# Startup of the input projection: order of the head loads, and the point at which the row norm of x is loaded and computed

A Trainium2 kernel in Tile, reviewed for correctness before it was run.

## The reference

~~~python
import math
import jax, jax.numpy as jnp
from jax import lax
import numpy as np
D_MODEL = 2048
BATCH = 1
SEQ = 256
DEPTH = 1
HEAD_DIM = 64
ATTN_WIDTH = D_MODEL // 2
N_Q_HEADS = ATTN_WIDTH // HEAD_DIM
N_KV_HEADS = N_Q_HEADS // 4
GQA_GROUP = N_Q_HEADS // N_KV_HEADS
N_BRANCH = 3
CMP_LEN = 32
CMP_STRIDE = 16
CMP_OVERLAP = CMP_LEN // CMP_STRIDE
SLC_LEN = 64
SLC_TOPK = 16
WINDOW = 512
Q_BLOCK = 64
CONV_CHANNELS = D_MODEL - ATTN_WIDTH
CONV_TAPS = 31
D_MIX = ATTN_WIDTH + CONV_CHANNELS
D_FF = ((8 * D_MODEL // 3 + 255) // 256) * 256
FFN_CONV_TAPS = 3
N_BUCKETS = 32
MAX_DISTANCE = 128
NORM_EPS = 1e-6
NEG_INF = -1e30
Q_COLS = ATTN_WIDTH
KV_COLS = N_BRANCH * 2 * N_KV_HEADS * HEAD_DIM
GATE_COLS = N_BRANCH * N_Q_HEADS
CONV_IN_COLS = 2 * CONV_CHANNELS
IN_COLS = Q_COLS + KV_COLS + GATE_COLS + CONV_IN_COLS
kernel_name = "hymba_nsa_conformer_convffn"
def rms_norm(x, g):
    xf = x.astype(jnp.float32)
    y = xf * lax.rsqrt(jnp.mean(xf * xf, axis=-1, keepdims=True) + NORM_EPS)
    return (y * g.astype(jnp.float32)).astype(x.dtype)
def layer_norm(x, g, b):
    xf = x.astype(jnp.float32)
    mu = jnp.mean(xf, axis=-1, keepdims=True)
    xc = xf - mu
    var = jnp.mean(xc * xc, axis=-1, keepdims=True)
    y = xc * lax.rsqrt(var + NORM_EPS) * g.astype(jnp.float32) + b.astype(jnp.float32)
    return y.astype(x.dtype)
def t5_bucket(dist):
    n = jnp.maximum(dist, 0)
    max_exact = N_BUCKETS // 2
    nf = jnp.maximum(n, 1).astype(jnp.float32)
    large = max_exact + (jnp.log(nf / max_exact) / math.log(MAX_DISTANCE / max_exact)
                         * (N_BUCKETS - max_exact)).astype(jnp.int32)
    large = jnp.minimum(large, N_BUCKETS - 1)
    return jnp.where(n < max_exact, n, large)
def masked_softmax(s, mask):
    s = jnp.where(mask, s.astype(jnp.float32), NEG_INF)
    p = jax.nn.softmax(s, axis=-1)
    return jnp.where(mask, p, 0.0)
def causal_depthwise_conv(x, w, b):
    taps, c = w.shape
    y = lax.conv_general_dilated(x, w[:, None, :].astype(x.dtype), window_strides=(1,),
                                 padding=[(taps - 1, 0)],
                                 dimension_numbers=('NWC', 'WIO', 'NWC'),
                                 feature_group_count=c)
    return y + b.astype(x.dtype)
def compress_tokens(tok, pos, w1, w2):
    b, t, h, d = tok.shape
    n_chunk = t // CMP_STRIDE
    n_cmp = n_chunk - CMP_OVERLAP + 1
    chunks = tok.reshape(b, n_chunk, CMP_STRIDE, h, d)
    blocks = jnp.concatenate([chunks[:, o:o + n_cmp] for o in range(CMP_OVERLAP)], axis=2)
    blocks = blocks + pos[None, None, :, None, :].astype(tok.dtype)
    flat = blocks.transpose(0, 1, 3, 2, 4).reshape(b, n_cmp, h, CMP_LEN * d)
    return jax.nn.silu(flat @ w1) @ w2
def nsa_attention(q, kv, gates, rel_bias, cmp_pos, cmp_w1, cmp_w2):
    b, t_len, hkv, g, dh = q.shape
    scale = HEAD_DIM ** -0.5
    k_cmp = compress_tokens(kv[:, :, 0, 0], cmp_pos[0], cmp_w1[0], cmp_w2[0])
    v_cmp = compress_tokens(kv[:, :, 0, 1], cmp_pos[1], cmp_w1[1], cmp_w2[1])
    n_cmp = k_cmp.shape[1]
    n_slc = t_len // SLC_LEN
    k_sel = min(SLC_TOPK, n_slc)
    k_slc = kv[:, :, 1, 0].reshape(b, n_slc, SLC_LEN, hkv, dh).transpose(0, 3, 1, 2, 4)
    v_slc = kv[:, :, 1, 1].reshape(b, n_slc, SLC_LEN, hkv, dh).transpose(0, 3, 1, 2, 4)
    pad = ((0, 0), (WINDOW, 0), (0, 0), (0, 0))
    k_win = jnp.pad(kv[:, :, 2, 0], pad)
    v_win = jnp.pad(kv[:, :, 2, 1], pad)
    ci_ = jnp.arange(n_cmp)[:, None]
    sj_ = jnp.arange(n_slc)[None, :]
    sel_map = ((ci_ * CMP_STRIDE < (sj_ + 1) * SLC_LEN) &
               (ci_ * CMP_STRIDE + CMP_LEN > sj_ * SLC_LEN)).astype(jnp.float32)
    cmp_end = jnp.arange(n_cmp, dtype=jnp.int32) * CMP_STRIDE + CMP_LEN - 1
    blk_ids = jnp.arange(n_slc, dtype=jnp.int32)[None, :]
    tab_t = rel_bias.reshape(N_BUCKETS, hkv, g).transpose(1, 0, 2)
    h_ar = jnp.arange(hkv)[None, :, None, None, None]
    gather_blocks = jax.vmap(jax.vmap(lambda blk, ii: blk[ii]))
    n_chunks = t_len // Q_BLOCK
    q_ch = q.reshape(b, n_chunks, Q_BLOCK, hkv, g, dh).transpose(1, 0, 3, 2, 4, 5)
    g_ch = gates.reshape(b, n_chunks, Q_BLOCK, hkv, g, N_BRANCH).transpose(1, 0, 3, 2, 4, 5)
    def chunk_fn(args):
        ci, qc, gc = args
        t = ci * Q_BLOCK + jnp.arange(Q_BLOCK, dtype=jnp.int32)
        qs = qc * scale
        s_cmp = jnp.einsum('bhqgd,bnhd->bhqgn', qs, k_cmp).astype(jnp.float32)
        bias_c = rel_bias[t5_bucket(t[:, None] - cmp_end[None, :])]
        bias_c = bias_c.reshape(Q_BLOCK, n_cmp, hkv, g).transpose(2, 0, 3, 1)
        valid_c = (cmp_end[None, :] <= t[:, None])[None, None, :, None, :]
        p_cmp = masked_softmax(s_cmp + bias_c.astype(jnp.float32), valid_c)
        o_cmp = jnp.einsum('bhqgn,bnhd->bhqgd', p_cmp.astype(v_cmp.dtype), v_cmp)
        imp = jnp.einsum('bhqgn,nj->bhqj', p_cmp, sel_map)
        cur = (t // SLC_LEN)[:, None]
        forced = (blk_ids == 0) | (blk_ids == cur) | (blk_ids == cur - 1)
        causal_blk = blk_ids * SLC_LEN <= t[:, None]
        imp = jnp.where(forced, jnp.inf, imp)
        imp = jnp.where(causal_blk, imp, -jnp.inf)
        _, idx = lax.top_k(imp, k_sel)
        kg = gather_blocks(k_slc, idx)
        vg = gather_blocks(v_slc, idx)
        pos = idx[..., None] * SLC_LEN + jnp.arange(SLC_LEN, dtype=jnp.int32)
        dist_s = t[None, None, :, None, None] - pos
        bias_s = jnp.moveaxis(tab_t[h_ar, t5_bucket(dist_s)], -1, 3)
        s_sel = jnp.einsum('bhqgd,bhqkld->bhqgkl', qs, kg).astype(jnp.float32)
        s_sel = (s_sel + bias_s.astype(jnp.float32)).reshape(b, hkv, Q_BLOCK, g, k_sel * SLC_LEN)
        valid_s = (dist_s >= 0).reshape(b, hkv, Q_BLOCK, 1, k_sel * SLC_LEN)
        p_sel = masked_softmax(s_sel, valid_s).reshape(b, hkv, Q_BLOCK, g, k_sel, SLC_LEN)
        o_sel = jnp.einsum('bhqgkl,bhqkld->bhqgd', p_sel.astype(vg.dtype), vg)
        kw = lax.dynamic_slice_in_dim(k_win, ci * Q_BLOCK, Q_BLOCK + WINDOW, axis=1)
        vw = lax.dynamic_slice_in_dim(v_win, ci * Q_BLOCK, Q_BLOCK + WINDOW, axis=1)
        kpos = ci * Q_BLOCK - WINDOW + jnp.arange(Q_BLOCK + WINDOW, dtype=jnp.int32)
        dist_w = t[:, None] - kpos[None, :]
        valid_w = ((dist_w >= 0) & (dist_w < WINDOW) & (kpos[None, :] >= 0))[None, None, :, None, :]
        bias_w = rel_bias[t5_bucket(dist_w)].reshape(Q_BLOCK, Q_BLOCK + WINDOW, hkv, g).transpose(2, 0, 3, 1)
        s_win = jnp.einsum('bhqgd,bshd->bhqgs', qs, kw).astype(jnp.float32)
        p_win = masked_softmax(s_win + bias_w.astype(jnp.float32), valid_w)
        o_win = jnp.einsum('bhqgs,bshd->bhqgd', p_win.astype(vw.dtype), vw)
        return gc[..., 0:1] * o_cmp + gc[..., 1:2] * o_sel + gc[..., 2:3] * o_win
    out = lax.map(chunk_fn, (jnp.arange(n_chunks, dtype=jnp.int32), q_ch, g_ch))
    out = out.transpose(1, 0, 3, 2, 4, 5)
    return out.reshape(b, t_len, ATTN_WIDTH)
def conformer_conv(h2, conv_w, conv_b, ln_g, ln_b):
    a, gate = jnp.split(h2, 2, axis=-1)
    u = a * jax.nn.sigmoid(gate)
    u = causal_depthwise_conv(u, conv_w, conv_b)
    u = layer_norm(u, ln_g, ln_b)
    return jax.nn.silu(u)
def conv_glu_ffn(h, w_up, cw, cb, w_down):
    u = causal_depthwise_conv(h @ w_up, cw, cb)
    a, gate = jnp.split(u, 2, axis=-1)
    return (jax.nn.silu(gate) * a) @ w_down
def setup_inputs(seed: int = 0) -> dict:
    key = jax.random.key(seed)
    ks = jax.random.split(key, 18)
    f32 = jnp.float32
    nrm = lambda k, shape, s: jax.random.normal(k, shape, f32) * s
    return {
        "x": nrm(ks[0], (BATCH, SEQ, D_MODEL), 1.0),
        "rel_bias": nrm(ks[1], (N_BUCKETS, N_Q_HEADS), 0.5),
        "mix_norm_g": 1.0 + nrm(ks[2], (DEPTH, D_MODEL), 0.02),
        "w_in": nrm(ks[3], (DEPTH, D_MODEL, IN_COLS), D_MODEL ** -0.5),
        "cmp_pos": nrm(ks[4], (DEPTH, 2, CMP_LEN, HEAD_DIM), 0.1),
        "cmp_w1": nrm(ks[5], (DEPTH, 2, CMP_LEN * HEAD_DIM, HEAD_DIM), (CMP_LEN * HEAD_DIM) ** -0.5),
        "cmp_w2": nrm(ks[6], (DEPTH, 2, HEAD_DIM, HEAD_DIM), HEAD_DIM ** -0.5),
        "conv_w": nrm(ks[7], (DEPTH, CONV_TAPS, CONV_CHANNELS), CONV_TAPS ** -0.5),
        "conv_b": nrm(ks[8], (DEPTH, CONV_CHANNELS), 0.01),
        "conv_ln_g": 1.0 + nrm(ks[9], (DEPTH, CONV_CHANNELS), 0.02),
        "conv_ln_b": nrm(ks[10], (DEPTH, CONV_CHANNELS), 0.01),
        "w_out": nrm(ks[11], (DEPTH, D_MIX, D_MODEL), D_MIX ** -0.5),
        "ffn_norm_g": 1.0 + nrm(ks[12], (DEPTH, D_MODEL), 0.02),
        "w_up": nrm(ks[13], (DEPTH, D_MODEL, 2 * D_FF), D_MODEL ** -0.5),
        "ffn_conv_w": nrm(ks[14], (DEPTH, FFN_CONV_TAPS, 2 * D_FF), FFN_CONV_TAPS ** -0.5),
        "ffn_conv_b": nrm(ks[15], (DEPTH, 2 * D_FF), 0.01),
        "w_down": nrm(ks[16], (DEPTH, D_FF, D_MODEL), D_FF ** -0.5),
        "final_norm_g": 1.0 + nrm(ks[17], (D_MODEL,), 0.02),
    }
def reference(x, rel_bias, mix_norm_g, w_in, cmp_pos, cmp_w1, cmp_w2, conv_w, conv_b,
              conv_ln_g, conv_ln_b, w_out, ffn_norm_g, w_up, ffn_conv_w, ffn_conv_b,
              w_down, final_norm_g):
    b, t_len, _ = x.shape
    splits = [Q_COLS, Q_COLS + KV_COLS, Q_COLS + KV_COLS + GATE_COLS]
    for l in range(DEPTH):
        h = rms_norm(x, mix_norm_g[l])
        proj = h @ w_in[l]
        q, kv, gate_logits, conv_in = jnp.split(proj, splits, axis=-1)
        q = q.reshape(b, t_len, N_KV_HEADS, GQA_GROUP, HEAD_DIM)
        kv = kv.reshape(b, t_len, N_BRANCH, 2, N_KV_HEADS, HEAD_DIM)
        gates = jax.nn.sigmoid(gate_logits).reshape(b, t_len, N_KV_HEADS, GQA_GROUP, N_BRANCH)
        attn = nsa_attention(q, kv, gates, rel_bias, cmp_pos[l], cmp_w1[l], cmp_w2[l])
        conv = conformer_conv(conv_in, conv_w[l], conv_b[l], conv_ln_g[l], conv_ln_b[l])
        x = x + jnp.concatenate([attn, conv], axis=-1) @ w_out[l]
        h = rms_norm(x, ffn_norm_g[l])
        x = x + conv_glu_ffn(h, w_up[l], ffn_conv_w[l], ffn_conv_b[l], w_down[l])
    return rms_norm(x, final_norm_g)
_drawn_inputs = setup_inputs
def setup_inputs(seed=0):
    import zlib
    import numpy as np
    out = dict(_drawn_inputs(seed))
    spreads = {}
    factors = {'mix_norm_g': 5.15,
     'conv_b': 19.758,
     'conv_ln_g': 18.777,
     'conv_ln_b': 38.337,
     'ffn_norm_g': 4.195,
     'ffn_conv_b': 21.42,
     'final_norm_g': 22.551,
     'cmp_pos': 3.05}
    for name, (base, spread) in spreads.items():
        noise = np.random.default_rng([zlib.crc32(name.encode()), seed]).standard_normal(out[name].shape)
        drawn = base * np.exp(spread * noise) if base else spread * noise
        out[name] = __import__('jax').numpy.asarray(drawn.astype(out[name].dtype))
    for name, factor in factors.items():
        out[name] = (out[name] * factor).astype(out[name].dtype)
    return out
~~~

## The kernel before

This version passed the check below.

Parts that the change does not touch are left out, as marked.

~~~python
import math
from contextlib import ExitStack
import numpy as np
import concourse.bass as bass
import concourse.tile as tile
from concourse import mybir
from concourse._compat import with_exitstack
from concourse.masks import make_identity
F32 = mybir.dt.float32
F32R = mybir.dt.float32r
AF = mybir.ActivationFunctionType
OP = mybir.AluOpType
PSUM = bass.MemoryType.PSUM
P = 128
T = 256
D = 2048
KD = D // P
HD = 64
NCONV = 1024
TAPS = 31
FF = 5632
NFT = FF // P
NCMP = 15
NC0 = 7
EPS = 1e-6
BIG = 1e30
OUT_ORDER = ((0, 0), (1, 0), (2, 0), (0, 1), (1, 1), (2, 1), (3, 0), (3, 1), (0, 2), (0, 3), (1, 2), (1, 3),
             (2, 2), (2, 3), (3, 2), (3, 3))
OUT_K = [(b, i) for b in "ac" for i in range(8)]
CW = 2048
POOLED = (5, 32)
SLOT = {(0, 0): 0, (1, 1): 1, (1, 0): 2, (0, 1): 3}
KINDS = ("DDDDSSDSSSDSSDSSSDSSDD",
         "DDSDSSDSSSDSSDSSSDSSDD")
SPAIRS = [p for p in range(22) if "S" in KINDS[0][p] + KINDS[1][p]]
CUTS = ((0, 1), (1, 2), (2, 4), (4, 5), (5, 6), (6, 8), (8, 10), (10, 12), (12, 14), (14, 16))
THIRD = {1: (0, 2), 2: (2, 4), 4: (4, 6), 5: (6, 8), 9: (8, 16)}
EARLY = 4
def head_of_slot(s):
    i, r = divmod(s, 2)
    return (i // 4) * 8 + r * 4 + i % 4
@with_exitstack
def hybrid_trunk(ctx: ExitStack, tc: tile.TileContext, a: dict, out: bass.AP):
    nc = tc.nc
    consts = ctx.enter_context(tc.tile_pool(name="consts", bufs=1))
    wpool = ctx.enter_context(tc.tile_pool(name="w", bufs=3))
    psum = ctx.enter_context(tc.tile_pool(name="ps", bufs=1, space=PSUM))
    bank = [psum.tile([P, 512], F32, name=f"bank{i}") for i in range(8)]
    UP_BANKS = bank[2:] + bank[:2]
    ctx.enter_context(tc.manual_schedule())
    chunks = []
    chunks += [None, None]
    for n in range(22):
        chunks.append((a["w_t"][n], CW))
    for kh in range(2):
        chunks.append((a["w_v"][kh], CW))
    for kq in range(4):
        chunks.append((a["w_vg"][kq], 4 * 304))
# ... lines 59 to 68 left out
            chunks.append((a["w_d"][h, k2], CW))
    down0 = len(chunks) - NFT
    kinds = {down0 + i: k for i, k in enumerate(KINDS[0] + KINDS[1])}
    NR, NB, LA = 3, 3, 2
    st = {"dma": 3, "split": 3, "use": 0}
    raws, parts, pieces = {}, {}, []
    late, lows, late_pool, far_sums = [], [], [], {}
    clock = {"pe": 0.0, "dve": 0.0}
    def w_dma():
        c = st["dma"]
        if c >= len(chunks):
            return
        st["dma"] += 1
        src, n = chunks[c]
        if c in kinds and c - down0 > 3 and (c - down0) % 4 == 3:
            raws[c] = late_pool[0].tile([P, CW], F32, name="wraw4", bufs=1)
        else:
            raws[c] = wpool.tile([P, CW], F32, name="wraw", bufs=NR)
        if c in far_sums:
            n = 1536
            nc.sync.dma_start(raws[c][:, n:], far_sums[c])
        nc.sync.dma_start(raws[c][:, :n], src[:, :n])
    def w_pump(count=99):
        for _ in range(min(count, len(pieces))):
            pieces.pop(0)()
    def sub_split(hi, lo, src):
        nc.scalar.activation(hi, src, AF.Copy)
        return lambda: nc.vector.tensor_sub(lo, src, hi.bitcast(F32))
    def down_split(c):
        for f in lows[:]:
            f()
        lows.clear()
        raw = raws.pop(c)
        if (c - down0) % 4 == 3:
            h = late_pool[0].tile([P, CW], F32R, name="wh4", bufs=1)
            l = late_pool[0].tile([P, CW], F32R, name="wl4", bufs=1)
        else:
            h = wpool.tile([P, CW], F32R, name="wh", bufs=NB)
            l = wpool.tile([P, CW], F32R, name="wl", bufs=NB)
        if kinds[c] == "D":
            parts[c] = (h, l)
            sub_split(h, l, raw)()
            for _ in range(2 if c == down0 + 4 else 1):
                w_dma()
            return
        xh = mixp.tile([P, CW], F32R, name="xh", tag="xt", bufs=4)
        xl = mixp.tile([P, CW], F32R, name="xl", tag="xt", bufs=4)
        parts[c] = (h, l, xh, xl)
        x = late_pool[0].tile([P, 1536], F32, name="sums", bufs=1)
# ... lines 118 to 122 left out
        raw_low()
        for _ in range(2 if c == down0 + 4 else 1):
            w_dma()
        lows.append(sub_split(xh[:, :1536], xl[:, :1536], x))
    def w_split(cuts):
# ... lines 128 to 133 left out
        n = chunks[c][1]
        raw = raws.pop(c)
        h = wpool.tile([P, CW], F32R, name="wh", bufs=NB)
        l = wpool.tile([P, CW], F32R, name="wl", bufs=NB)
# ... lines 138 to 141 left out
        def low(sl, last):
            (nc.gpsimd if pooled else nc.vector).tensor_sub(l[:, sl], raw[:, sl], h[:, sl].bitcast(F32))
            if not pooled:
                clock["dve"] += 0.0011 * n / cuts
            if last:
                w_dma()
        cut = [slice(i * n // cuts, (i + 1) * n // cuts) for i in range(cuts)]
        for i in range(0, cuts, 2):
            pieces.extend(lambda sl=sl: high(sl) for sl in cut[i:i + 2])
            pieces.extend(lambda sl=sl: low(sl, sl is cut[-1]) for sl in cut[i:i + 2])
    def w_next(cuts=1, ahead=LA):
# ... lines 153 to 162 left out
        if cuts == 1 or POOLED[0] <= st["split"] - 1 < POOLED[1]:
            w_pump()
        now = late[:]
        late.clear()
        if now:
            clock["dve"] = max(clock["dve"], clock["pe"])
        for f in now:
            f()
        return parts.pop(c)
    def mm3(ps, wh, wl, xh, xl, first, last):
        nc.tensor.matmul(ps, wh, xh, start=first, stop=False)
        nc.tensor.matmul(ps, wh, xl, start=False, stop=False)
        nc.tensor.matmul(ps, wl, xh, start=False, stop=last)
        clock["pe"] += 0.36
    def mm_down(ps, xh, xl, wh, wl, first, last):
        if last or ps.shape[-1] < 512:
            return mm_rows(ps, xh, xl, wh, wl, first, last)
        nc.tensor.matmul(ps, xh, wh, start=first, stop=False)
        nc.tensor.matmul(ps[:, :256], xl, wh[:, :256], start=False, stop=False)
        nc.tensor.matmul(ps, xh, wl, start=False, stop=False)
        nc.tensor.matmul(ps[:, 256:], xl, wh[:, 256:], start=False, stop=False)
        clock["pe"] += 0.7
    def mm_rows(ps, xh, xl, wh, wl, first, last):
        nc.tensor.matmul(ps, xh, wh, start=first, stop=False)
        nc.tensor.matmul(ps, xh, wl, start=False, stop=False)
        nc.tensor.matmul(ps, xl, wh, start=False, stop=last)
        clock["pe"] += 0.7
    ident = consts.tile([P, P], F32, name="ident")
    make_identity(nc, ident)
    ones = consts.tile([P, P], F32, name="ones")
    nc.vector.memset(ones, 1.0)
    inv_c = consts.tile([P, P], F32, name="inv_c")
    nc.vector.memset(inv_c, 1.0 / NCONV)
    half = consts.tile([P, 1], F32, name="half")
    nc.vector.memset(half, -0.5)
    ffn_g = consts.tile([P, KD], F32, name="ffn_g")
    def mean_of(pool, parts_, count, acc=EPS):
        for p_ in parts_:
            ms = pool.tile([P, 1], F32, name="ms", bufs=4)
# ... lines 202 to 204 left out
    def rstd_of(pool, parts_, count, acc=EPS):
        r = pool.tile([P, 1], F32, name="rstd", bufs=2)
        nc.gpsimd.tensor_tensor(r, mean_of(pool, parts_, count, acc), half, op=OP.pow)
        return r
    def norm_evac(src, k, g):
        nc.scalar.activation(xt_h[k], src, AF.Copy, scale=g[:, k:k + 1])
        nc.vector.scalar_tensor_tensor(xt_l[k], src, g[:, k:k + 1], xt_h[k].bitcast(F32),
                                       op0=OP.mult, op1=OP.subtract)
    x_rows = a["x"].rearrange("(t p) d -> p t d", p=P)
    mixp = ctx.enter_context(tc.tile_pool(name="mix", bufs=1))
    xt = [mixp.tile([P, 4, 2, T], F32R, name="xt", bufs=4) for _ in range(4)]
    xt_h, xt_l = [[xt[k // 4][:, k % 4, i] for k in range(KD)] for i in range(2)]
    rB = mixp.tile([P, T], F32, name="rB")
    with ExitStack() as mx:
        ap = mx.enter_context(tc.tile_pool(name="ap", bufs=1))
        wk = mx.enter_context(tc.tile_pool(name="wk", bufs=2))
        oh = ap.tile([33, 512], F32, name="oh", tag="oh")
        rbn = ap.tile([33, 16], F32, name="rbn")
        cw = ap.tile([P, 8, TAPS + 3], F32, name="cw")
        w1 = ap.tile([P, 16, 2, HD], F32, name="w1", tag="w1")
        w2 = ap.tile([P, HD], F32, name="w2")
        def load_small():
            nc.sync.dma_start(oh, a["onehot"])
            nc.sync.dma_start(rbn[:32], a["rel_slots"])
            nc.sync.dma_start(cw, a["conv_vecs"])
        ha = mixp.tile([P, KD + 8 * 512], F32, name="ha", tag="x2")
        raw2 = wpool.tile([P, CW], F32, name="wraw", bufs=NR)
        hb4 = [ap.tile([P, 4 * 512], F32, name=f"hb{i}", tag=tg) for i, tg in enumerate(("mah", "mal"))]
        mix_g = ha[:, :KD]
        heads, at = [], KD
        for n, (lo, hi) in enumerate(CUTS):
            w = 512 * (hi - lo)
            tile_, c0 = (ha, at) if hi <= 8 else (hb4[lo // 4 - 2], lo % 4 * 512)
            d0 = 0 if n == 0 else c0
            nc.sync.dma_start(tile_[:, d0:c0 + w], a["head"][:, at - c0 + d0:at + w])
            heads.append([tile_[:, c0 + i * w // 4:c0 + j * w // 4] for i, j in ((0, 2), (2, 3), (3, 4))])
            at += w
            if n in THIRD:
                sl = slice(*[k * P for k in THIRD[n]])
                nc.sync.dma_start(raw2[:, sl], a["w_t"][0, :, sl])
        w_dma()
        xr = [ap.tile([P, D], F32, name=f"xr{t}", tag=tg) for t, tg in enumerate(("y", "us"))]
        for t in range(2):
            nc.sync.dma_start(xr[t], x_rows[:, t])
        w_dma()
        load_small()
        nc.scalar.dma_start(ffn_g, a["vecs"][:, :KD])
        warm = wk.tile([P, 2], F32, name="rv", bufs=1)
        nc.scalar.activation(warm, ones[:, :2], AF.Sigmoid)
        for _ in range(10):
            nc.tensor.matmul(bank[0][:, :P], ones, ones, start=True, stop=True)
        for c in range(3):
            parts[c] = (wpool.tile([P, CW], F32R, name="wh", bufs=NB), wpool.tile([P, CW], F32R, name="wl", bufs=NB))
        def head_split(c, sl, raw):
            h, l = parts[c]
            nc.scalar.activation(h[:, sl], raw, AF.Copy)
            nc.vector.tensor_sub(l[:, sl], raw, h[:, sl].bitcast(F32))
        def x_high(xk, k):
            nc.scalar.activation(xt_h[k], xk, AF.Copy, scale=mix_g[:, k:k + 1])
        def x_low(xk, k):
            nc.vector.scalar_tensor_tensor(xt_l[k], xk, mix_g[:, k:k + 1], xt_h[k].bitcast(F32),
                                           op0=OP.mult, op1=OP.subtract)
        for n, ((lo, hi), (xc, *wc)) in enumerate(zip(CUTS, heads)):
            xs = [(xc[:, (k - lo) * T:(k - lo + 1) * T], k) for k in range(lo, hi)]
            sl = slice(lo * P, hi * P)
            if n < EARLY:
                h, l = parts[0]
# ... lines 272 to 277 left out
                head_split(1, sl, wc[1])
            else:
                for xk in xs:
                    x_high(*xk)
                    x_low(*xk)
                for c, raw in enumerate(wc):
                    head_split(c, sl, raw)
            if n in THIRD:
                sl = slice(*[k * P for k in THIRD[n]])
                head_split(2, sl, raw2[:, sl])
        ssq = ap.tile([P, 2, 2], F32, name="ssq")
        rc = ap.tile([P, 2], F32, name="rc")
        xdg = ap.tile([P, 2, P], F32, name="xdg", tag="kT")
        sq = ap.tile([P, D], mybir.dt.bfloat16, name="sq", tag="tok")
        sqd = ap.tile([P, D // 2], mybir.dt.bfloat16, name="sqd", tag="vt")
        def x_rstd():
            for t, i in ((0, 0), (0, 1), (1, 0)):
                sl = slice(i * 1024, (i + 1) * 1024)
                nc.scalar.activation(sq[:, sl], xr[t][:, sl], AF.Square, accum_out=ssq[:, t, i:i + 1])
            for t in range(2):
                ms = mean_of(wk, [ssq[:, t, i:i + 1] for i in range(2)], D)
                nc.gpsimd.tensor_tensor(rc[:, t:t + 1], ms, half, op=OP.pow)
                if t == 0:
                    nc.vector.tensor_tensor_reduce(out=sqd, in0=xr[1][:, 1024:], in1=xr[1][:, 1024:], scale=1.0,
                                                   scalar=0.0, op0=OP.mult, op1=OP.add, accum_out=ssq[:, 1, 1:2])
                nc.vector.tensor_scalar_mul(xdg[:, t], ident, rc[:, t:t + 1])
        def x_spread():
            for t in range(2):
                nc.tensor.matmul(bank[7][:, t * P:(t + 1) * P], ones, xdg[:, t], start=True, stop=True)
# ... lines 307 to 311 left out
        scratch = nc.dram_tensor("rel_scratch", (16, 384), F32, kind="Internal").ap()
        CU0 = P - 32
        alive = ap.tile([P, 1], F32, name="alive")
        wb = mixp.tile([P, 16, T], F32, name="wb", tag="x2")
# ... lines 316 to 318 left out
        def tab_rel():
            pr = bank[4]
            nc.tensor.matmul(pr[:16, :384], rbn, oh[:, P:], start=True, stop=True)
            rtab = wk.tile([16, 384], F32, name="rtab", tag="e", bufs=6)
# ... lines 323 to 327 left out
        ma_h = ap.tile([P, 8, T], F32R, name="ma_h", tag="mah")
        ma_l = ap.tile([P, 8, T], F32R, name="ma_l", tag="mal")
        side, steps, conf, conf2, turn = [], [], [], [], {"n": 0}
        behind = []
        cbst = {"q": 0, "done": 0, "glu": False}
        def fill(lead):
            while side and clock["dve"] < clock["pe"] + lead:
                q = side[turn["n"] % min(2, len(side))]
                turn["n"] += 1
                q.pop(0)()
                if not q:
                    side.remove(q)
                clock["dve"] += 0.4
            if not side:
                clock["dve"] = max(clock["dve"], clock["pe"])
        def step(count=1, force=False, at=1):
            for _ in range(count):
                if conf and (force or not conf[0][0] or clock["pe"] > cf["at"] + conf[0][0]) and (at in (1, 2) or len(conf[0]) == 3):
                    cost, f = conf.pop(0)[1:3]
                    clock["dve"] = max(clock["dve"], clock["pe"]) + cost
                    cf["at"] = clock["dve"]
                    f()
                if steps:
                    clock["dve"] += 0.15 if cbst["glu"] else 0.05
                    steps.pop(0)()
        def hook(i, ticks={}):
            if i in ticks:
                for _ in range(ticks[i]):
                    attn_tick()
            due, first = behind[:], not side
            behind.clear()
            for f in due if first else ():
                f()
            w_pump(1)
            step(at=i)
            fill(1.0 if i in ticks else 0.8 if cbst["q"] else 2.0)
            for f in () if first else due:
                f()
            if not side and cbst["glu"] and "b" not in cf:
                conf_steps()
        def tile_chunk(ps, ticks={}):
# ... lines 369 to 374 left out
        PADT = TAPS - 1 + T
        y = ap.tile([P, 8, T], F32, name="y", tag="y")
        free = [bank[6][:, :T], bank[7][:, :T]]
        cf = {}
        def taps(j):
            acc = []
            def first():
                acc.append(free.pop(0))
                nc.scalar.activation(acc[0], us[:, j, TAPS - 1:], AF.Identity,
                                     scale=cw[:, j, TAPS - 1:TAPS], bias=cw[:, j, TAPS:TAPS + 1])
            def tap(k):
                last = k == TAPS - 2
                nc.vector.scalar_tensor_tensor(y[:, j] if last else acc[0], us[:, j, k:k + T], cw[:, j, k:k + 1], acc[0],
                                               op0=OP.mult, op1=OP.add)
                if last:
                    free.append(acc[0])
                    y_sum(j)
            def y_sum(j):
# ... lines 393 to 396 left out
                out = bank[7][:, T:] if cf["n"] < 8 else wk.tile([P, T], F32, name="ys", tag="sg")
                nc.vector.tensor_add(out, cf["y"], y[:, j])
                cf["y"] = out
                clock["dve"] += 0.4
            side.append([first] + [lambda k=k: tap(k) for k in range(TAPS - 1)])
        steps.extend([lambda: None] * 19 + [tab_neg] + [lambda: None] * 6 + [tab_rel, lambda: None, tab_load]
                     + [lambda: None] * 6 + [load_cmp])
        def glu_gate(gb):
            sg = wk.tile([P, T], F32, name="sg")
            nc.vector.tensor_mul(sg, gb, rB)
            nc.scalar.activation(sg, sg, AF.Sigmoid)
            clock["dve"] += 0.4
            return sg
        def glu(j, ab, sg):
            nc.vector.tensor_mul(ab, ab, rB)
            nc.vector.tensor_mul(us[:, j, TAPS - 1:], ab, sg)
            clock["dve"] += 0.8
            taps(j)
        for j in range(8):
            gb, ab = [b[:, :T] for b in bank[2 * (j if j < 3 else (j + 1) % 2):][:2]]
            if j == 0:
                st["use"] = 3
                ps3 = gb, ab, bank[2][:, :T]
                for n, cut in enumerate(CUTS):
                    if n < EARLY:
                        for c, i, j in ((0, 0, 0), (0, 1, 0), (1, 0, 0), (0, 0, 1), (1, 0, 1), (1, 1, 0)):
                            for k in range(*cut):
                                nc.tensor.matmul(ps3[c], parts[c][i][:, k * P:(k + 1) * P], (xt_h, xt_l)[j][k],
                                                 start=k + i + j == 0, stop=False)
                                clock["pe"] += 0.12
                    for c, (lo, hi) in ((0, cut), (1, cut), (2, THIRD.get(n, (0, 0)))):
                        wh, wl = parts[c]
                        for k in range(lo, hi) if c == 2 or n >= EARLY else ():
                            sl = slice(k * P, (k + 1) * P)
                            mm3(ps3[c], wh[:, sl], wl[:, sl], xt_h[k], xt_l[k], k == 0, k == KD - 1)
                for c in range(3):
                    parts.pop(c)
                w_split(2)
                w_pump()
                x_rstd()
                w_split(2)
                w_pump()
                first = gb, ab
                continue
            if j > 1:
                tile_chunk(gb)
            if j == 1:
                tok = ap.tile([P, 2, 5, P], F32, name="tok", tag="tok")
                nc.gpsimd.memset(tok[:, :, 4], 0.0)
                us = ap.tile([P, 8, PADT], F32, name="us", tag="us")
                nc.gpsimd.memset(us[:, :, :TAPS - 1], 0.0)
                tile_chunk(ab)
                x_spread()
                sg = [glu_gate(first[0])]
                late.append(lambda sg=sg: (glu(0, first[1], sg[0]), clock.update(dve=clock["dve"] + 1.5)))
                steps[:0] = [lambda gb=gb, ab=ab: glu(1, ab, glu_gate(gb))]
            else:
                sg = []
                late.append(lambda gb=gb, sg=sg: sg.append(glu_gate(gb)))
                tile_chunk(ab)
                late.append(lambda j=j, ab=ab, sg=sg: glu(j, ab, sg[0]))
        late.append(lambda: cbst.update(glu=True))
        def conf_sum(name, src):
            cf[name] = wk.tile([P, T], F32, name=name, tag="sg")
            nc.vector.tensor_reduce(cf[name], src.rearrange("p j t -> p t j"), axis=mybir.AxisListType.X, op=OP.add)
        def conf_mean(t):
            nc.tensor.matmul(cf["b"][:, t * P:(t + 1) * P], inv_c, cf["y"][:, t * P:(t + 1) * P], start=True, stop=True)
        def conf_var():
            for t in range(2):
                for i, name in enumerate(("s0", "s1")):
                    nc.tensor.matmul(cf["v"][:, t:t + 1], cf[name][:, t * P:(t + 1) * P], inv_c[:, :1],
                                     start=i == 0, stop=i == 1)
        def conf_diag(cols):
            cf["d"] = wk.tile([P, 2, P], F32, name="dg", tag="sg")
            for t in range(2):
                nc.vector.tensor_scalar_mul(cf["d"][:, t], ident, cols[:, t:t + 1])
        def conf_spread(t):
# ... lines 474 to 478 left out
        def conf_sq(j0):
            cf["s"] = ap.tile([P, 4, T], F32, name="s2", tag="tok")
            nc.scalar.activation(cf["s"], y[:, j0:j0 + 4], AF.Square)
        def conf_rstd():
            rv = wk.tile([P, 2], F32, name="rv", bufs=1)
# ... lines 484 to 491 left out
        def conf_split(j0):
            if j0 == 0:
                cf["o"] = (ap.tile([P, 8, T], F32R, name="mc_h", tag="us"), ap.tile([P, 8, T], F32R, name="mc_l", tag="mc_l"))
# ... lines 495 to 497 left out
        def conf_steps():
            cf["at"] = clock["dve"]
            cf["b"], cf["v"] = bank[7][:, T:], bank[6][:, 384:386]
            conf.extend((
# ... lines 502 to 509 left out
        for n in range(4):
            kv, i = divmod(n, 2)
            kb = bank[n]
            tile_chunk(kb[:, :T])
            clock["dve"] = max(clock["dve"], clock["pe"])
            for r in range(2):
                src = kb[64 * r:64 * r + 64, :T].rearrange("p (u e) -> p e u", e=2)
                for e in range(2):
                    dst = tok[64 * e:64 * e + 64, kv, 2 * i + r]
                    rbe = rB[64 * r:64 * r + 64].rearrange("p (u e) -> p e u", e=2)[:, e]
                    nc.vector.tensor_mul(dst, src[:, e], rbe)
                    clock["dve"] += 0.3
        kc = ap.tile([P, 2, 2, 16], F32, name="kc")
        nc.gpsimd.memset(kc, 0.0)
        vc_h, vc_l = [ap.tile([P, 2, 2, 2, HD], F32R, name=n) for n in ("vc_h", "vc_l")]
# ... lines 525 to 527 left out
        def cmp_in():
            for i in range(16):
                for kv in range(2):
                    nc.tensor.matmul(bank[4][64 * kv:64 * kv + 64, :75], w1[:, i, kv], tok[:, kv, :, i:i + 113:8],
                                     start=i == 0, stop=i == 15)
                clock["pe"] += 0.2
        def cmp_sig(kv):
            h = slice(64 * kv, 64 * kv + 64)
            ph = bank[4][h, :75]
            hb = wk.tile([P, 1], F32, name="hb")
            nc.vector.tensor_copy(hb[h], ph[:, 60:61])
            if kv == 0:
                cm["sgm"] = wk.tile([P, 60], F32, name="sgm", bufs=1)
# ... lines 541 to 543 left out
        def cmp_silu(kv):
            h, ph, hb, sgm = cm[kv]
            cm[kv] = hd = wk.tile([P, 4, 32], F32, name="hd", tag="q32")
# ... lines 547 to 560 left out
        def cmp_keep():
# ... lines 562 to 565 left out
            for j in range(4):
                sl = slice(32 * j, 32 * j + 32)
                src = pv[sl, :2 * HD].rearrange("p (q n) -> p q n", q=2)
                nc.scalar.activation(vc_h[sl, j // 2, :, j % 2], src, AF.Copy)
                nc.vector.tensor_sub(vc_l[sl, j // 2, :, j % 2], src, vc_h[sl, j // 2, :, j % 2].bitcast(F32))
        steps.extend((lambda: None, lambda: None, lambda: None, lambda: None, cmp_in, lambda: None, lambda: cmp_sig(0), lambda: cmp_sig(1),
                      lambda: cmp_silu(0), lambda: cmp_silu(1), lambda: None, lambda: None, lambda: None, cmp_out, lambda: None, cmp_keep))
        k_h = ap.tile([P, 2, 2, 2, T], F32R, name="k_h", tag="mc_l")
        k_l = ap.tile([P, 2, 2, 2, T], F32R, name="k_l", tag="kT")
        def k_evac(n):
            br, q = divmod(n, 2)
            k32 = bank[n][:, :T]
            nc.vector.tensor_mul(k32, k32, rB)
            clock["dve"] += 1.3
            for r in range(2):
                h, o = slice(64 * r, 64 * r + 64), slice(64 - 64 * r, 128 - 64 * r)
# ... lines 582 to 591 left out
        for n in range(4):
            tile_chunk(bank[n][:, :T])
            late.append(lambda n=n: k_evac(n))
        vt = ap.tile([P, 2, 2, 2, 2, HD], F32, name="vt")
        def v_evac(t, br, src):
            nc.scalar.activation(vt[:, t, br], src.rearrange("p (q r d) -> p q r d", q=2, r=2), AF.Copy,
                                 scale=rc[:, t:t + 1])
        gates = ap.tile([P, 3, 16, 2], F32, name="gates")
        vb = bank[0:2]
        for kh in range(2):
            wh, wl = [w.rearrange("p (k c) -> p k c", c=256) for w in w_next(2)]
            for k in range(8):
# ... lines 604 to 606 left out
                for t in range(2):
# ... lines 608 to 611 left out
                    nc.tensor.matmul(o, xt_l[kt][:, sl], wh[:, k], start=False, stop=kt == KD - 1)
                    clock["pe"] += 0.36
        late.extend(lambda t=t, src=vb[t][:, :256]: v_evac(t, 0, src) for t in range(2))
        vb = bank[2:4]
        for kq in range(4):
            wh, wl = [w[:, :4 * 304].rearrange("p (k c) -> p k c", c=304) for w in w_next(2)]
            for k in range(4):
                kt = kq * 4 + k
                hook(k)
                for t in range(2):
# ... lines 622 to 625 left out
                    nc.tensor.matmul(o, xt_l[kt][:, sl], wh[:, k], start=False, stop=kt == KD - 1)
                    clock["pe"] += 0.42
        def vg_evac(vb=vb):
            for t in range(2):
# ... lines 630 to 635 left out
            nc.vector.tensor_mul(gates[:, 0, :, 0], gates[:, 0, :, 0], alive.to_broadcast([P, 16]))
        late.append(vg_evac)
        qs = ap.tile([P, 4, 2, T], F32R, name="qs", tag="w1")
        q32, split_q = {}, set()
        def q_evac(i, bank):
            q32[i] = wk.tile([P, T], F32, name="q32", tag="q32", bufs=2)
            nc.vector.scalar_tensor_tensor(q32[i], bank[:, :T], -(HD ** -0.5), rB, op0=OP.mult, op1=OP.mult)
            clock["dve"] += 1.3
        def q_split(i):
            for r in range(2):
# ... lines 646 to 653 left out
        pct = ap.tile([P, 4, T], F32R, name="pct", tag="oh")
        pcb = ap.tile([P, 2, 4, 32], F32R, name="pcb")
        nc.gpsimd.memset(pcb.bitcast(F32)[:, :, :, NCMP:], 0.0)
        def cmp_scores(m):
            cm["b"] = bank[1] if m < 3 else bank[7][:, T:]
            for t in range(2):
                for g in range(2):
# ... lines 661 to 663 left out
        def cmp_exp(m):
            cm["e"] = e = wk.tile([P, 2, 4, NCMP], F32, name="ec", tag="sg")
            nc.gpsimd.memset(e[:, 0, :, NC0:], BIG)
            for t, n in ((0, NC0), (1, NCMP)):
                u = CU0 + t * P
                src = cm["b"][:, 64 * t:64 * t + 64].rearrange("p (s n) -> p s n", n=16)
                nc.vector.tensor_add(e[:, t, :, :n], src[:, :, :n],
                                     wb[:, 4 * m:4 * m + 4, u - 16 * (n - 1):u + 1:16][:, :, ::-1])
            mn = wk.tile([P, 2, 4], F32, name="mnc", bufs=1)
# ... lines 673 to 676 left out
        def cmp_probs(m):
            e = cm["e"]
            sm = wk.tile([P, 2, 4], F32, name="smc", bufs=1)
# ... lines 680 to 685 left out
        def cmp_tr(m):
            pg = bank[0] if m < 3 else bank[5]
            for t in range(2):
                nc.tensor.matmul(pg[:, t * P:(t + 1) * P], pcb.bitcast(F32)[:, t].rearrange("p s n -> p (s n)"), ident,
# ... lines 690 to 692 left out
        def cmp_branch(m):
            steps[:0] = [lambda f=f: f(m) for f in
                       ((lambda m: None, cmp_scores, cmp_exp, cmp_raise, cmp_probs, lambda m: None, cmp_tr) if m < 3 else
                        (cmp_scores, cmp_exp, cmp_raise, cmp_probs, lambda m: None, cmp_tr))]
        units = [(i, r, br) for i in range(8) for r in range(2) for br in range(2)]
        US = {}
# ... lines 699 to 701 left out
        def st_scores(n):
# ... lines 703 to 705 left out
            q, q4 = qs[:, i % 4, r], i // 4
            for t, s in enumerate(st_bank(n)):
                sl, ks = slice(t * P, (t + 1) * P), slice(0, (t + 1) * P)
                nc.tensor.matmul(s, q[:, sl], k_h[:, r, q4, :, ks], start=True, stop=False)
                nc.tensor.matmul(s, q[:, sl], k_l[:, r, q4, :, ks], start=False, stop=True)
        def st_min(n):
            i, r, br = units[n]
            e = wk.tile([P, 384], F32, name="e", bufs=6)
            mn = wk.tile([P, 2], F32, name="mn", bufs=4)
            sl = 2 * i + r
            for t, (lo, hi, b0) in enumerate(HALVES):
                s = st_bank(n)[t][:, br * (hi - lo):(br + 1) * (hi - lo)]
                nc.vector.tensor_tensor_reduce(out=e[:, lo:hi], in0=s, in1=wb[:, sl, T - 1 - b0::-1],
                                               scale=1.0, scalar=3e38, op0=OP.add, op1=OP.min,
                                               accum_out=mn[:, t:t + 1])
            US[n] = [e, mn]
        def st_exp(n):
            e, mn = US[n]
            if n % 2 == 0:
                US["l"] = wk.tile([P, 2, 2], F32, name="lsum", bufs=4)
            lsum = US["l"]
            for t, (lo, hi, _) in enumerate(HALVES):
                nc.scalar.activation(e[:, lo:hi], e[:, lo:hi], AF.Exp, scale=-1.0, bias=mn[:, t:t + 1],
                                     accum_out=lsum[:, n % 2, t:t + 1])
            US[n] = [e, lsum]
# ... lines 731 to 736 left out
        def st_scale(n):
            i, r, br = units[n]
            e, lsum = US[n]
            for t, (lo, hi, _) in enumerate(HALVES):
                nc.gpsimd.tensor_scalar_mul(e[:, lo:hi], e[:, lo:hi], lsum[:, br, t:t + 1])
        def st_pt(n):
            return bank[6 if n % 2 else 3][:, :384]
        def st_transpose(n):
            e, pt = US[n][0], st_pt(n)
# ... lines 746 to 748 left out
        def st_evac(n):
            es = wk.tile([P, 384], F32, name="es", bufs=5)
# ... lines 751 to 778 left out
        NU = len(units)
        DEEP = 8
        HALVES = ((0, P, P), (P, 384, 0))
        def attn_tick():
# ... lines 783 to 785 left out
            tick["n"] += 1
            clock["pe"] += 1.1
            clock["dve"] = max(clock["dve"], clock["pe"] - 1.1) + 1.1
            for f, d in ((st_out, DEEP), (st_transpose, 6), (st_scores, 0), (st_low, 10), (st_rec, 4), (st_min, 1),
                         (st_evac, 7), (st_high, 9), (st_scale, 4), (st_exp, 2)):
# ... lines 791 to 793 left out
        TICKS = {0: {}, 1: {2: 1, 3: 1}, 2: {0: 1, 1: 1, 2: 1, 3: 1}, 3: {0: 1, 1: 1, 2: 2, 3: 2}, 4: {0: 1, 1: 1, 2: 1}}
# ... lines 795 to 800 left out
        for i in range(8):
            if i == 2:
                fill(1e9)
            tile_chunk(bank[i % 2][:, :T], TICKS[min(i, 2)])
            late.append(lambda i=i: q_out(i))
        ss2 = mixp.tile([P, 2, 4], F32, name="ss2")
        sq2 = ap.tile([P, 512], mybir.dt.bfloat16, name="sq2", tag="tok")
        ob = [bank[0:2], bank[4:1:-2], bank[5:2:-2], bank[6:8]]
        x2 = None
        def out_part(n, ws, qr, g, t):
            wh, wl = ws
            for k in range(4):
                if k % 2 == 1:
                    hook(2 * t + k // 2, TICKS[(3, 2, 4)[min(n, 2)]])
                    if n == 0:
                        w_pump(1)
                src, kt = OUT_K[4 * g + k]
                mh, ml = cf["o"] if src == "c" else (ma_h, ma_l)
                sl = slice(k * 512, (k + 1) * 512)
# ... lines 820 to 833 left out
        for n, (qr, g) in enumerate(OUT_ORDER):
# ... lines 835 to 837 left out
            if n == 2:
                x2 = mixp.tile([P, 2, D], F32, name="x2")
# ... lines 840 to 866 left out
        def x2_rstd(t):
            if t == 0:
                dg.append(fu.tile([P, 2, P], F32, name="dg2", bufs=1))
# ... lines 870 to 875 left out
    with ExitStack() as fx:
        fp = fx.enter_context(tc.tile_pool(name="fp", bufs=1))
        fw = fx.enter_context(tc.tile_pool(name="fw", bufs=2))
        up_only = ExitStack()
        fu = up_only.enter_context(tc.tile_pool(name="fu", bufs=2))
        fcw = fu.tile([P, 2 * NFT, 4], F32, name="fcw", bufs=1)
        nc.scalar.dma_start(fcw, a["vecs"][:, KD:].rearrange("p (t k) -> p t k", k=4))
        gh_all = fp.tile([P, NFT, 2, P], F32R, name="gh")
        gfin = fp.tile([P, D], F32, name="gfin")
# ... lines 885 to 887 left out
        spill = fx.enter_context(tc.tile_pool(name="spill", bufs=1, space=bass.MemoryType.DRAM))
        gl_far = [spill.tile([P, 8, P], F32, name=f"glf{q}") for q in range(NFT // 4)]
        gs_far = [[spill.tile([P, 4, P], F32, name=f"gsf{i}{n}") for n in "hl"] for i in range(len(SPAIRS))]
        gn = {"n": 0}
        PAIRS = KINDS[0] + KINDS[1]
        def g_load():
# ... lines 894 to 898 left out
            gl = fw.tile([P, 8, P], F32R, name="gl", bufs=2)
            nc.gpsimd.dma_start(gl.bitcast(F32), gl_far[q])
            gq.append((gh_all[:, 4 * q:4 * q + 4].rearrange("p k a t -> p (k a) t"), gl))
        def sum_load(u):
            if u < len(PAIRS) and PAIRS[u] == "S":
                sq.append([late_pool[0].tile([P, 4, P], F32R, name=n, bufs=2) for n in ("gsh", "gsl")])
                for near, far in zip(sq[-1], gs_far[SPAIRS.index(u % 22)]):
                    nc.gpsimd.dma_start(near.bitcast(F32), far)
        def g_sums(b):
            s = fu.tile([P, 4, P], F32, name="gs", bufs=1)
# ... lines 909 to 913 left out
        for c in sorted(c for c in kinds if kinds[c] == "S"):
            src, far = chunks[c][0], spill.tile([P, 512], F32, name=f"sum{c - down0}")
# ... lines 916 to 926 left out
        def up_out(m, part, banks, ya):
            us_, ys = [], []
            def join():
                for i in range(2):
                    u = fu.tile([P, T], F32, name="u", bufs=4)
# ... lines 932 to 935 left out
            def three_taps():
                for i in range(2):
                    c = part * NFT + 2 * m + i
                    yt = fu.tile([P, T], F32, name="yt", bufs=8)
# ... lines 940 to 948 left out
            def gate():
                g32 = fu.tile([P, 4, P], F32, name="g32", bufs=1)
# ... lines 951 to 957 left out
            def g_high():
                gl = fu.tile([P, 4, P], F32R, name="glt", bufs=1)
                low.append(sub_split(gh_all[:, 2 * m:2 * m + 2].rearrange("p k a t -> p (k a) t"), gl, g[0]))
                far.append((gl_far[m // 2][:, 4 * (m % 2):4 * (m % 2) + 4], gl))
                if m in SPAIRS:
                    gsh, gsl = [fu.tile([P, 4, P], F32R, name=n, bufs=1) for n in ("gsht", "gslt")]
# ... lines 964 to 1001 left out
        NQ = NFT // 4
        ss3 = fp.tile([P, 2, 5], F32, name="ss3")
        sq3 = fp.tile([P, 512], mybir.dt.bfloat16, name="sq3")
# ... lines 1005 to 1015 left out
        def down_pair(h, p, g, j, nb):
# ... lines 1017 to 1019 left out
            if not late_pool:
# ... lines 1021 to 1023 left out
                late_pool.append(fx.enter_context(tc.tile_pool(name="fd", bufs=1)))
# ... lines 1025 to 1035 left out
        def combine(h, nb):
            x = {k: x2[:, k[0], h * 1024 + k[1] * 512:h * 1024 + (k[1] + 1) * 512] for k in names}
            s = {}
            def alloc():
                t = late_pool[0].tile([P, 1536], F32, name="cuv", tag="sums", bufs=1)
# ... lines 1041 to 1054 left out
        LAST = ((0, 512), (512, 768), (768, 1024))
# ... lines 1056 to 1170 left out
def kernel(**inputs):
# ... lines 1172 to 1177 left out
    for name, v in arrays.items():
        feed[f"in_{name}"] = v
        aps[name] = nc.dram_tensor(f"in_{name}", v.shape, mybir.dt.from_np(v.dtype), kind="ExternalInput").ap()
    out = nc.dram_tensor("out_0", (T, D), F32, kind="ExternalOutput").ap()
# ... lines 1182 to 1186 left out
~~~

## The change

The change shortens the start of the kernel by giving the DMA queue to what the first matmuls need. The third weight tile now streams in two-block pieces beside cuts 5 to 9, and chunk 3 is loaded in two halves. The row copy of x and the small tables are loaded only after the head's matmuls have been emitted. The row statistics `x_rstd` become the first deferred step. Spreading them into `rB`, and gating the first two conv tiles, moves to the trip `j == 2`.

~~~diff
--- before.py
+++ after.py
@@ -33,9 +33,9 @@
 KINDS = ("DDDDSSDSSSDSSDSSSDSSDD",
          "DDSDSSDSSSDSSDSSSDSSDD")
 SPAIRS = [p for p in range(22) if "S" in KINDS[0][p] + KINDS[1][p]]
 CUTS = ((0, 1), (1, 2), (2, 4), (4, 5), (5, 6), (6, 8), (8, 10), (10, 12), (12, 14), (14, 16))
-THIRD = {1: (0, 2), 2: (2, 4), 4: (4, 6), 5: (6, 8), 9: (8, 16)}
+THIRD = {1: (0, 2), 2: (2, 4), 4: (4, 6)} | {5 + i: (6 + 2 * i, 8 + 2 * i) for i in range(5)}
 EARLY = 4
 def head_of_slot(s):
     i, r = divmod(s, 2)
     return (i // 4) * 8 + r * 4 + i % 4
@@ -86,9 +86,10 @@
             raws[c] = wpool.tile([P, CW], F32, name="wraw", bufs=NR)
         if c in far_sums:
             n = 1536
             nc.sync.dma_start(raws[c][:, n:], far_sums[c])
-        nc.sync.dma_start(raws[c][:, :n], src[:, :n])
+        for lo, hi in ((0, n // 2), (n // 2, n)) if c == 3 else ((0, n),):
+            nc.sync.dma_start(raws[c][:, lo:hi], src[:, lo:hi])
     def w_pump(count=99):
         for _ in range(min(count, len(pieces))):
             pieces.pop(0)()
     def sub_split(hi, lo, src):
@@ -241,14 +242,16 @@
             at += w
             if n in THIRD:
                 sl = slice(*[k * P for k in THIRD[n]])
                 nc.sync.dma_start(raw2[:, sl], a["w_t"][0, :, sl])
-        w_dma()
-        xr = [ap.tile([P, D], F32, name=f"xr{t}", tag=tg) for t, tg in enumerate(("y", "us"))]
-        for t in range(2):
-            nc.sync.dma_start(xr[t], x_rows[:, t])
-        w_dma()
-        load_small()
+        for _ in range(2):
+            w_dma()
+        xr = []
+        def load_rows():
+            for t, tg in enumerate(("y", "us")):
+                xr.append(ap.tile([P, D], F32, name=f"xr{t}", tag=tg))
+                nc.sync.dma_start(xr[t], x_rows[:, t])
+            load_small()
         nc.scalar.dma_start(ffn_g, a["vecs"][:, :KD])
         warm = wk.tile([P, 2], F32, name="rv", bufs=1)
         nc.scalar.activation(warm, ones[:, :2], AF.Sigmoid)
         for _ in range(10):
@@ -432,25 +435,28 @@
                 for c in range(3):
                     parts.pop(c)
                 w_split(2)
                 w_pump()
-                x_rstd()
+                load_rows()
                 w_split(2)
                 w_pump()
                 first = gb, ab
+                steps[:1] = [x_rstd]
                 continue
             if j > 1:
                 tile_chunk(gb)
+            if j == 2:
+                x_spread()
+                sg = [glu_gate(first[0][0])]
+                late.append(lambda sg=sg: (glu(0, first[0][1], sg[0]), clock.update(dve=clock["dve"] + 1.5)))
+                steps[:0] = [lambda: glu(1, first[1][1], glu_gate(first[1][0]))]
             if j == 1:
                 tok = ap.tile([P, 2, 5, P], F32, name="tok", tag="tok")
                 nc.gpsimd.memset(tok[:, :, 4], 0.0)
                 us = ap.tile([P, 8, PADT], F32, name="us", tag="us")
                 nc.gpsimd.memset(us[:, :, :TAPS - 1], 0.0)
                 tile_chunk(ab)
-                x_spread()
-                sg = [glu_gate(first[0])]
-                late.append(lambda sg=sg: (glu(0, first[1], sg[0]), clock.update(dve=clock["dve"] + 1.5)))
-                steps[:0] = [lambda gb=gb, ab=ab: glu(1, ab, glu_gate(gb))]
+                first = first, (gb, ab)
             else:
                 sg = []
                 late.append(lambda gb=gb, sg=sg: sg.append(glu_gate(gb)))
                 tile_chunk(ab)
~~~

## The check

The check is the build for the chip, then a run in the instruction-level simulator with its race detector on. The run must end, and the outputs must be finite and agree with the reference within bounds. The ways it can end:

A. it passes
B. a data race: two accesses to the same memory (SBUF, PSUM or DRAM) that nothing orders, a PSUM bank conflict among them
C. a semaphore race: a wait that different increments can meet, or an increment or clear that is not ordered with a wait and can change what the wait sees
D. deadlock or hang: instructions wait on each other for ever, whether the build finds the cycle, the simulator stops, or the run times out
E. NaN or inf turns up in an output or on the way
F. wrong values: finite, but they differ from the reference by more than the check allows
G. a read of memory that was never written or still holds another tile's data, or an access out of bounds
H. the build refuses the kernel: no space, an operand or instruction that the hardware rules do not allow, or a check of the builder such as low-precision accumulation
I. the chip stops the program with an error

## The review, before the run

Slot order is the highest risk. The change moves instructions past tiles that share a tag in `ap`, which has `bufs=1`, so each such tag has exactly one slot.

**Tag "tok".** `sq = ap.tile([P, D], mybir.dt.bfloat16, name="sq", tag="tok")` is written only by the Square activations in `x_rstd`. Previously `x_rstd()` ran at `j == 0`, before `tok` was touched. Now `steps[:1] = [x_rstd]` queues it, and in these trips steps are popped only by `step()` inside `hook`.

The `j == 0` trip then does `continue`. The `j == 1` trip skips `tile_chunk(gb)` and goes to `nc.gpsimd.memset(tok[:, :, 4], 0.0)`. The first visible hook after that belongs to `tile_chunk(ab)`. The code's first-write order is therefore `tok`, then `sq`.

A slot is granted at first write, so `tok` takes the only one. `sq` must wait until every access to `tok` is done:
- Among the later writes of `tok` are `nc.vector.tensor_mul(dst, src[:, e], rbe)`, which need `rB`.
- `rB` comes from `x_spread`, which needs `xdg`, then `rc`, then `ssq`.
- `ssq` is the `accum_out` of the Square whose main output is `sq`.
- The last readers of `tok` are the `cmp_in` matmuls, later still.

So `sq` waits for `tok`, and `tok` waits for `sq`. No slack in the order breaks this cycle.

**Tag "us".** The same inversion appears here. `xr[1]` is loaded in `load_rows` and holds the slot. `nc.gpsimd.memset(us[:, :, :TAPS - 1], 0.0)` is emitted before `x_rstd` reads `xr[1]`. Alone it might clear if ScalarE and VectorE ran ahead, because those two reads do not visibly need GpSimd. But the Square on `xr[1]` also writes `sq`, which is stuck. Two `pow` operations of `x_rstd` also sit behind this memset on GpSimd.

**Tag "y".** `y = ap.tile(...)` is now called before the `xr[0]` tile. By first write, the DMA into `xr[0]` still precedes `y`, whose first write is the last tap. This is safe under that rule. If slots went by `tile()` call, it would be a second cycle, since `y` needs `rB`.

**Tags "kT" and "vt".** `xdg` is written before `k_l`, and `sqd` before `vt`. Safe.

**THIRD.** Keys 5 to 9 give (6,8), (8,10), (10,12), (12,14), (14,16), the same ranges as their `CUTS`. Every `xt_h[k]` is present, blocks 0 to 15 are covered once, and `stop` falls on k = 15. Safe.

**Chunk 3 halves.** The two DMAs cover [0,1024) and [1024,2048) of one tile, and `far_sums` concerns only the down chunks. Safe.

**`wraw`, NR = 3.** `raw2`, c = 3 and c = 4 fill it. c = 5 follows the last low piece of c = 3 and reuses the slot of `raw2`, whose readers are already emitted. Safe.

**PSUM.** Tile 0 stays in banks 0 and 1, tile 1 in banks 2 and 3, tile 2 in banks 4 and 5. Tile 0's `glu` is in `late`, drained by the `w_next` of tile 2's `ab`, before `j == 3` rewrites bank 0. Tile 1's `glu` is a step in the same trip, before `j == 4` takes banks 2 and 3. `x_spread` uses bank 7 before `taps` does. Safe.

**Small tables.** `load_small` is emitted long before `tab_neg`, `tab_rel` and the taps. Safe.

**Semaphores and numerics.** There are no manual semaphores in the shown code. The arithmetic is unchanged; only its timing moves.

The least trusted place is the pair of memsets at `j == 1` against the deferred `x_rstd`. With one slot per tag this is a circular wait, and the build should report it.

A 6%, B 1%, C 1%, D 84%, E 1%, F 1%, G 3%, H 3%, I 0%.

Forecast: D.

## The result

The version deadlocked.

~~~text
DeadlockException: Deadlock detected!
Tile us_418 (needed by I-419, InstMemset from kernel.py::456) is waiting for a slot of tag 'us' (without tag= or offset=, a tile's tag is its name) of pool 'ap' (bufs=1); all of that tag's slots are held by xr1_403.
Tile sq_242 (needed by I-434, InstActivation from kernel.py::299) is waiting for a slot of tag 'tok' of pool 'ap' (bufs=1); all of that tag's slots are held by tok_416.
Tile wraw_498 (needed by I-499, InstDMACopy from kernel.py::91) is waiting for a slot of tag 'wraw' (without tag= or offset=, a tile's tag is its name) of pool 'w' (bufs=3); all of that tag's slots are held by wraw_399, wraw_414, wraw_426.
If the tiles on a line above must be live at the same time, raise bufs= for their tag or give some of them another tag.
  line 1188, in kernel: with tile.TileContext(nc) as tc:
~~~

## The repair

A later version passed the same check. Against the failing version:

~~~diff
--- before.py
+++ after.py
@@ -239,22 +239,21 @@
             d0 = 0 if n == 0 else c0
             nc.sync.dma_start(tile_[:, d0:c0 + w], a["head"][:, at - c0 + d0:at + w])
             heads.append([tile_[:, c0 + i * w // 4:c0 + j * w // 4] for i, j in ((0, 2), (2, 3), (3, 4))])
             at += w
             if n in THIRD:
                 sl = slice(*[k * P for k in THIRD[n]])
                 nc.sync.dma_start(raw2[:, sl], a["w_t"][0, :, sl])
         for _ in range(2):
             w_dma()
-        xr = []
+        xr = [ap.tile([P, D], F32, name=f"xr{t}", tag=tg) for t, tg in enumerate(("y", "us"))]
         def load_rows():
-            for t, tg in enumerate(("y", "us")):
-                xr.append(ap.tile([P, D], F32, name=f"xr{t}", tag=tg))
+            for t in range(2):
                 nc.sync.dma_start(xr[t], x_rows[:, t])
             load_small()
         nc.scalar.dma_start(ffn_g, a["vecs"][:, :KD])
         warm = wk.tile([P, 2], F32, name="rv", bufs=1)
         nc.scalar.activation(warm, ones[:, :2], AF.Sigmoid)
         for _ in range(10):
             nc.tensor.matmul(bank[0][:, :P], ones, ones, start=True, stop=True)
         for c in range(3):
             parts[c] = (wpool.tile([P, CW], F32R, name="wh", bufs=NB), wpool.tile([P, CW], F32R, name="wl", bufs=NB))
@@ -436,30 +435,31 @@
                     parts.pop(c)
                 w_split(2)
                 w_pump()
                 load_rows()
                 w_split(2)
                 w_pump()
                 first = gb, ab
                 steps[:1] = [x_rstd]
                 continue
+            if j == 2:
+                tok = ap.tile([P, 2, 5, P], F32, name="tok", tag="tok")
+                nc.gpsimd.memset(tok[:, :, 4], 0.0)
+                us = ap.tile([P, 8, PADT], F32, name="us", tag="us")
+                nc.gpsimd.memset(us[:, :, :TAPS - 1], 0.0)
             if j > 1:
                 tile_chunk(gb)
             if j == 2:
                 x_spread()
                 sg = [glu_gate(first[0][0])]
                 late.append(lambda sg=sg: (glu(0, first[0][1], sg[0]), clock.update(dve=clock["dve"] + 1.5)))
                 steps[:0] = [lambda: glu(1, first[1][1], glu_gate(first[1][0]))]
             if j == 1:
-                tok = ap.tile([P, 2, 5, P], F32, name="tok", tag="tok")
-                nc.gpsimd.memset(tok[:, :, 4], 0.0)
-                us = ap.tile([P, 8, PADT], F32, name="us", tag="us")
-                nc.gpsimd.memset(us[:, :, :TAPS - 1], 0.0)
                 tile_chunk(ab)
                 first = first, (gb, ab)
             else:
                 sg = []
                 late.append(lambda gb=gb, sg=sg: sg.append(glu_gate(gb)))
                 tile_chunk(ab)
                 late.append(lambda j=j, ab=ab, sg=sg: glu(j, ab, sg[0]))
         late.append(lambda: cbst.update(glu=True))
         def conf_sum(name, src):
~~~

## Which parts matter

Each of these was run through the same check:

- only the part of the repair at lines 248 to 251 (from `xr = []`) of the failing version: deadlocked, as before
- only the part of the repair at lines 445 to 445 (from `if j > 1:`) of the failing version: passed the check

## Why

**Lines at fault.** `steps[:1] = [x_rstd]` defers the row statistics. The memsets of `tok` and `us` stay in the `j == 1` trip, where they now come before those statistics in code order. Pool `ap` has `bufs=1`, so each of these tags has one slot.

**Code order in the failing version:**
1. In the `j == 0` trip, `load_rows()` writes `xr[1]`, which takes the slot of tag "us".
2. In the `j == 1` trip, `nc.gpsimd.memset(tok[:, :, 4], 0.0)` takes the slot of tag "tok".
3. Next, `nc.gpsimd.memset(us[:, :, :TAPS - 1], 0.0)` asks for the slot of "us".
4. A later hook pops `x_rstd`. Its first Square is the first write of `sq`, tag "tok". The reads of `xr[1]` follow it in the same function.

**The main cycle.** The holder, `tok`, comes first and the waiter, `sq`, second: "sq_242 (needed by I-434 ...) ... held by tok_416". The slot of `tok` is free only after all its accesses. Among them is `nc.vector.tensor_mul(dst, src[:, e], rbe)`, which reads `rB`. `x_spread` needs `xdg`, which needs `rc`, then `ssq`. `ssq` is the `accum_out` of the very Squares that write `sq`. So `tok` cannot finish until `sq` is written.

**The "us" line.** The holder `xr1_403` comes first and the waiter, the memset I-419 at line 456, second. `xr[1]` is released only by its reads in `x_rstd`. One is the third Square, which writes the stuck `sq` too.

**The "wraw" line.** Holders wraw_399, wraw_414 and wraw_426 come before the waiter wraw_498, one more tile than `NR = 3` slots. The likely reading is that a split that would free a weight tile stands behind a blocked instruction on its engine: `low` goes to `nc.gpsimd` when `pooled`, and the blocked `us` memset is on GpSimd. Part of that split is left out, so this is inferred.

Before the change, `x_rstd()` was called in the `j == 0` trip. Both `sq` and the reads of `xr[1]` then preceded the memsets, and no cycle existed.

**The repair.** Its new block under `if j == 2:` puts the `tok` and `us` tiles and memsets after the tile chunk of the `j == 1` trip, where `x_rstd` is popped. The order is again `sq` before `tok`, and the reads of `xr[1]` before `us`. The part at line 445 alone passed the check, so it decides. It removes the circular dependency itself and so is a cure.

The part at lines 248 to 251 only moves the `tile()` calls of `xr` out of `load_rows`. Alone it still deadlocked. The first writes, the DMAs, stay where they were, so it has nothing to do with the fault.

**Not settled.** The passing part is named as line 445 only, while the deleted memsets stand at 453 to 456. It is not stated whether the deletion was included. If it was not, the old memsets wrote tiles that nothing else uses, because both names are rebound in the `j == 2` trip. The old `tok` would then free its slot right after its memset, which also breaks the main cycle. In that case the `us` memset also stayed ahead of `x_rstd` and the run passed, so the "us" inversion would not block by itself. If the deletion was included, that is open: moving only `tok`, or giving `sq` its own tag, was not run.

## On a chip

The build stopped with `DeadlockException` on leaving the TileContext, so no program existed to run on a chip. The Trainium skill's page "Debugging Trainium Hangs" lists an unsatisfiable set of dependencies among the causes of kernel hangs. What this order would do if it were emitted anyway is not shown.

## The review in hindsight

The review was right, and the deciding step was comparing first writes instead of `tile()` calls: "The code's first-write order is therefore `tok`, then `sq`." It then followed `tok` through `rB`, `xdg`, `rc` and `ssq` back to the Square that writes `sq`. The tool's numbers bear this out: sq_242 was created long before tok_416, yet `tok` holds the slot.

It also found the second reported line, `us` behind `xr1`, and said that this pair alone might clear. Whether a run settles that depends on whether the run of line 445 kept the old memsets.

Its remark that the early `tile()` call of `y` is harmless fits the run of the part at line 445 alone, which kept the late `xr` tiles and passed.

One small gap: it closed tag "wraw" as safe, and the tool lists that tag. That line is most likely a consequence of the other blocked instructions and not a separate fault, but the review did not foresee it among the waiters.

## What to carry to other kernels

When a computation is deferred into a queue of later steps, list every tile it writes or reads, scratch outputs included, and find who else shares each tag. With `bufs=1`, compare the order of first writes, since a `tile()` call far above says nothing about who gets the slot. Then follow the holder's remaining accesses: if any depends on the waiter's result, the build deadlocks. In a report of several waiting tiles, look for the pair that closes the cycle first, because others may only be stuck behind it.
